# A change to a kernel

A Trainium2 kernel in Tile. Each change is traced through the code before it is run; then its result is given, and at the end why.

## The inputs

From the reference program:

~~~python
D_MODEL = 2048
BATCH = 1
SEQ = 256
DEPTH = 1
MIX_WIDTH = D_MODEL
POOL_WIDTH = MIX_WIDTH // 2
POOL_WINDOWS = (2, 4, 8, 16)
POOL_GROUP = POOL_WIDTH // len(POOL_WINDOWS)
ATTN_WIDTH = MIX_WIDTH - POOL_WIDTH
HEAD_DIM = 128
N_HEADS = ATTN_WIDTH // HEAD_DIM
DILATED_PATTERNS = ((128, 1), (512, 4), (2048, 16))
MAX_WINDOW = max(w for w, _ in DILATED_PATTERNS)
Q_BLOCK = 128
IN_WIDTH = POOL_WIDTH + 3 * ATTN_WIDTH
D_FF = 4 * D_MODEL
NORM_EPS = 1e-6
N_MEM = 256
D_MIX = D_MODEL
D_DELTA = D_MIX // 2
D_CONV = D_MIX - D_DELTA
DN_HEADS = 8
DN_HEAD_DIM = D_DELTA // DN_HEADS
DN_CONV_W = 4
DN_CHUNK = 64
CF_CONV_W = 31
XA_HEADS = 4
XA_HEAD_DIM = D_MODEL // XA_HEADS
D_FF_2 = 4 * D_MODEL
EPS = 1e-6
D_IN = 4 * D_DELTA + 2 * DN_HEADS + 2 * D_CONV
_drawn_inputs = setup_inputs
def setup_inputs(seed=0):
    out = dict(first_inputs(seed))
    for name, value in second_inputs(seed + 1).items():
        if name != "x":
            out[name + "_2"] = value
    return out
def setup_inputs(seed=0):
    import zlib
    import numpy as np
    out = dict(_drawn_inputs(seed))
    spreads = {}
    factors = {'norm_mix_g_2': 3.596,
     'dn_norm_g_2': 8.0,
     'cf_dw_b_2': 3.221,
     'cf_ln_g_2': 20.3,
     'cf_ln_b_2': 23.556,
     'norm_xa_g_2': 8.0,
     'norm_mem_g_2': 8.0,
     'norm_mlp_g_2': 12.62,
     'norm_final_g_2': 22.649}
    for name, (base, spread) in spreads.items():
        noise = np.random.default_rng([zlib.crc32(name.encode()), seed]).standard_normal(out[name].shape)
        drawn = base * np.exp(spread * noise) if base else spread * noise
        out[name] = __import__('jax').numpy.asarray(drawn.astype(out[name].dtype))
    for name, factor in factors.items():
        out[name] = (out[name] * factor).astype(out[name].dtype)
    return out
~~~

## The kernel

This version passes the check below. Parts that the changes do not touch are left out, as marked.

~~~python
import math
from contextlib import ExitStack
import numpy as np
import concourse.bacc as bacc
import concourse.bass as bass
import concourse.tile as tile
from concourse import mybir
from concourse.bass_utils import run_bass_kernel_spmd
F32 = mybir.dt.float32
F32R = mybir.dt.float32r
I32 = mybir.dt.int32
AF = mybir.ActivationFunctionType
ALU = mybir.AluOpType
AX = mybir.AxisListType
D = 2048
T = 256
KT = D // 128
EPS = 1e-6
HEADS = 8
WINDOWS = (2, 4, 8, 16)
# ... lines 21 to 26 stand in the diff
    ("g_fin", 16), ("g_mix2", 16), ("g_dn", 1), ("cf_b", 8), ("ln_g", 8), ("ln_b", 8),
    ("g_xa", 16), ("g_mem", 16), ("g_mlp2", 16), ("g_fin2", 16),
    ("dn_w", 96), ("cf_w", 248), ("a_log", 8), ("dt_bias", 8),
# ... lines 30 to 36 left out
CON_COLS = [
    ("ident", 128), ("dist", 384), ("logc", 384), ("tri", 128), ("mid", 128),
    ("after", 128), ("causal", 128), ("winv", 16),
# ... lines 40 to 46 left out
def shape_constants():
    p = np.arange(128)
    c = np.zeros((128, NCON), np.float32)
    def put(name, v):
        o, w = CON_OFF[name]
        c[:, o:o + w] = v
# ... lines 53 to 66 left out
def build(ctx, tc, a):
    nc = tc.nc
    PSUM = bass.MemoryType.PSUM
    cp = ctx.enter_context(tc.tile_pool(name="cp", bufs=1))
    wp = ctx.enter_context(tc.tile_pool(name="wp", bufs=3))
    p2 = ctx.enter_context(tc.tile_pool(name="p2", bufs=50))
    tp = ctx.enter_context(tc.tile_pool(name="tp", bufs=3))
    mm = ctx.enter_context(tc.tile_pool(name="mm", bufs=4, space=PSUM))
    sm = ctx.enter_context(tc.tile_pool(name="sm", bufs=4, space=PSUM))
    dp = ctx.enter_context(tc.tile_pool(name="dp", bufs=1, space=bass.MemoryType.DRAM))
    X = cp.tile([128, KT, T], F32, name="X")
    vec = cp.tile([128, NVEC], F32, name="vec")
    con = cp.tile([128, NCON], F32, name="con")
    ones = cp.tile([128, 1], F32, name="ones")
    avg = cp.tile([128, 128], F32, name="avg")
    def V(name, i=None, n=1):
        o, w = VEC_OFF[name]
        if i is None:
            return vec[:, o:o + w]
        return vec[:, o + i:o + i + n]
    def C(name):
        o, w = CON_OFF[name]
        return con[:, o:o + w]
    ident = C("ident")
    def big(dt=F32, name="b"):
        return p2.tile([128, 512], dt, name=name, tag="p2")
    class Packed:
        def __init__(self, n, name):
            self.t = [big(F32, name) for _ in range((n + 1) // 2)]
# ... lines 96 to 102 stand in the diff
        return tp.tile([128, w], F32, name=tag, tag=f"{tag}{w}", bufs=bufs)
    def psum(name="ps"):
        return sm.tile([128, 512], F32, name=name, tag="sm")
    def mul(out, x, y, eng=None):
        (eng or nc.vector).tensor_mul(out, x, y)
    def add(out, x, y, eng=None):
        (eng or nc.vector).tensor_add(out, x, y)
    def stt(out, x, s, y, op0, op1):
        nc.vector.scalar_tensor_tensor(out=out, in0=x, scalar=s, in1=y, op0=op0, op1=op1)
    def wload(src):
        raw = wp.tile([128, 1024], F32, name="raw", tag="raw", bufs=5)
        nc.sync.dma_start(out=raw, in_=src)
        hi = wp.tile([128, 1024], F32R, name="wH", tag="wH", bufs=3)
        nc.scalar.copy(hi, raw)
        lo = wp.tile([128, 1024], F32R, name="wL", tag="wL", bufs=3)
        nc.vector.tensor_sub(lo, raw, hi.bitcast(F32))
        return hi, lo
    def split(src, scale=None, name="a"):
        t = big(F32R, name)
        if scale is None:
            nc.scalar.copy(t[:, :256], src)
            nc.vector.tensor_sub(t[:, 256:], src, t[:, :256].bitcast(F32))
        else:
            nc.scalar.activation(t[:, :256], src, AF.Copy, scale=scale)
            stt(t[:, 256:], src, scale, t[:, :256].bitcast(F32), ALU.mult, ALU.subtract)
        return t
    def halves(ps, p=128):
        c = tmp("c")
        nc.scalar.copy(c[:p], ps[:p, 256:])
# ... lines 132 to 137 stand in the diff
            ps = {f: mm.tile([128, 512], F32, name="mm", tag="mm") for f in group}
            for kg in range(nkg):
                for f in group:
                    hi, lo = wload(W(f, kg))
                    for k in range(8):
                        x = at[kg * 8 + k]
                        first = kg == 0 and k == 0
                        last = kg == nkg - 1 and k == 7
                        w = slice(k * 128, k * 128 + 128)
                        nc.tensor.matmul(ps[f], lhsT=hi[:, w], rhs=x, start=first, stop=False)
                        nc.tensor.matmul(ps[f][:, :256], lhsT=lo[:, w], rhs=x[:, :256],
# ... lines 149 to 154 stand in the diff
            for kg in range(8):
                hi, lo = wload(W(n, kg))
                for k in range(2):
                    x = at[kg * 2 + k]
                    first = kg == 0 and k == 0
                    last = kg == 7 and k == 1
                    w = slice(k * 512, k * 512 + 512)
                    for t in range(2):
                        xh = x[:, t * 128:t * 128 + 128]
                        xl = x[:, 256 + t * 128:256 + t * 128 + 128]
# ... lines 165 to 172 stand in the diff
        nc.vector.tensor_scalar(out=ri, in0=v.bitcast(I32), scalar1=1, scalar2=None,
                                op0=ALU.logical_shift_right)
        nc.vector.tensor_scalar(out=ri, in0=ri, scalar1=-1, scalar2=RSQRT_SEED,
                                op0=ALU.mult, op1=ALU.add)
        h = tiny(w, "h")
        nc.vector.tensor_scalar(out=h, in0=v, scalar1=-0.5, scalar2=None, op0=ALU.mult)
        t = tiny(w, "t")
        for _ in range(3):
            mul(t, r, r)
            mul(t, t, h)
            stt(r, t, 1.5, r, ALU.add, ALU.mult)
        return r
    class Stat:
        def __init__(self):
            self.acc = long("acc")
            self.n = 0
        def add_sq(self, src, scale=1.0):
            if self.n == 0:
                nc.scalar.activation(self.acc, src, AF.Square, scale=scale)
            else:
                q = tmp("sq")
                nc.scalar.activation(q, src, AF.Square, scale=scale)
                add(self.acc, self.acc, q, nc.gpsimd)
            self.n += 1
        def mean(self, n, eps=EPS):
            ps = psum()
            for t in range(2):
                nc.tensor.matmul(ps[:, t:t + 1], lhsT=self.acc[:, t * 128:t * 128 + 128], rhs=ones,
                                 start=True, stop=True)
            v = tiny(2, "v")
            nc.vector.tensor_scalar(out=v, in0=ps[:, :2], scalar1=1.0 / n, scalar2=eps,
                                    op0=ALU.mult, op1=ALU.add)
            return v
        def rstd(self, n):
            return rsqrt(self.mean(n), 2)
    def bcast(r):
        ps = psum()
        for t in range(2):
            nc.tensor.matmul(ps[:, t * 128:t * 128 + 128], lhsT=r[:, t:t + 1].to_broadcast([128, 128]),
                             rhs=ident, start=True, stop=True)
        b = long("rb")
        nc.scalar.copy(b, ps[:, :256])
        return b
# ... lines 216 to 226 left out
    at = [in_stage(k, V("g_mix", k), st) for k in range(KT)]
    r1 = st.rstd(D)
    r1b = bcast(r1)
# ... lines 230 to 235 left out
    def evac_u(f, ps):
# ... lines 237 to 255 left out
        if f % 2 == 1:
            for o in range(2):
# ... lines 258 to 262 left out
                nc.scalar.activation(yp[i], po[:, :256], AF.Copy, scale=V("pool_scale", i))
                stp.add_sq(yp[i])
            dcur.clear()
    gemm_f(lambda f, kg: a["w_in_f"][f, kg], [[f] for f in range(8)], at, evac_u)
    vt = [[None, None], [None, None]]
    def evac_v(n, t, ps):
        vt[t][n] = big(F32, "v")
        nc.scalar.activation(vt[t][n], ps, AF.Copy, scale=r1[:, t:t + 1])
    gemm_t(lambda n, kg: a["w_in_t"][n, kg], range(2), at, evac_v)
    ymix = [None] * 16
    def norm_out(raw, gname, st, base):
        rb = bcast(st.rstd(1024))
        for i in range(8):
            y = tmp("t")
            stt(y, raw[i], V(gname, i), rb, ALU.mult, ALU.mult)
            ymix[base + i] = split(y)
    norm_out(yp, "g_pool", stp, 0)
# ... lines 280 to 285 stand in the diff
        stt(t, C("dist"), -SLOPES[h], C("logc"), ALU.mult, ALU.add)
        ps = psum()
        nc.tensor.matmul(ps[:, :128], lhsT=q[:, :128], rhs=k[:, :128], start=True, stop=True)
        nc.tensor.matmul(ps[:, 128:384], lhsT=q[:, 128:], rhs=k, start=True, stop=True)
        stt(t, ps[:, :384], 128.0 ** -0.5, t, ALU.mult, ALU.add)
        m = tiny(2, "m")
        nc.vector.reduce_max(m[:, 0:1], t[:, :128], axis=AX.X)
        nc.vector.reduce_max(m[:, 1:2], t[:, 128:], axis=AX.X)
        nm = tiny(2, "nm")
        nc.vector.tensor_scalar(out=nm, in0=m, scalar1=-1.0, scalar2=None, op0=ALU.mult)
        p = big(F32, "ap")[:, :384]
        l = tiny(2, "l")
        nc.scalar.activation(p[:, :128], t[:, :128], AF.Exp, bias=nm[:, 0:1], accum_out=l[:, 0:1])
        nc.scalar.activation(p[:, 128:], t[:, 128:], AF.Exp, bias=nm[:, 1:2], accum_out=l[:, 1:2])
# ... lines 300 to 310 stand in the diff
        nc.tensor.matmul(po[:, 128:256], lhsT=vt[1][h // 4][:, c], rhs=pts[:, 256:], start=False, stop=True)
        nc.scalar.copy(ya[h], po[:, :256])
        sta.add_sq(ya[h])
    def evac_qk(f, ps):
        h, is_k = f % 8, f >= 16
        s = halves(ps)
        if not is_k:
            qk[h] = big(F32, "qk")
# ... lines 319 to 327 stand in the diff
    def residual(gain, rb=None, after=None):
        st = Stat()
        nxt = [None] * KT
        def evac(f, ps):
            s = halves(ps)
            if rb is not None:
                mul(s, s, rb)
            add(X[:, f, :], X[:, f, :], s)
            if gain is not None:
                nxt[f] = split(X[:, f, :], gain(f))
            st.add_sq(X[:, f, :])
            if after is not None:
                after(f)
        return evac, nxt, st
    ev, at, st = residual(lambda f: V("g_mlp", f))
    gemm_f(lambda f, kg: a["w_out_f"][f, kg], SPLIT4, ymix, ev)
    def mlp(w1, w2, at, st, gain, after=None):
        r = st.rstd(D)
        rr = tiny(2, "rr")
        mul(rr, r, r)
# ... lines 348 to 367 left out
    mul(gg, V("g_fin"), V("g_mix2"))
    stg = Stat()
    at, st = mlp("w_up_f", "w_down_f", at, st, lambda f: gg[:, f:f + 1],
                 lambda f: stg.add_sq(X[:, f, :], V("g_fin", f)))
    r1 = st.rstd(D)
    m2 = stg.mean(D, 0.0)
    v2 = tiny(2, "v2")
    mul(v2, r1, r1)
    mul(v2, v2, m2)
    nc.vector.tensor_scalar(out=v2, in0=v2, scalar1=EPS, scalar2=None, op0=ALU.add)
    r2 = rsqrt(v2, 2)
    mul(r2, r2, r1)
    r1b = bcast(r1)
    cb = bcast(r2)
    half_w = cp.tile([128, 345], F32, name="half_w")
    o = VEC_OFF["dn_w"][0]
    nc.vector.tensor_scalar(out=half_w[:, :344], in0=vec[:, o:o + 344], scalar1=0.5, scalar2=None,
                            op0=ALU.mult)
    nc.vector.tensor_scalar(out=half_w[:, 344:345], in0=V("g_dn"), scalar1=0.5, scalar2=None,
                            op0=ALU.mult)
# ... lines 388 to 412 stand in the diff
        return x.rearrange("p (t h) -> p t h", t=2)
    def ts(out, x, s1, s2, o0, o1=None):
        if o1 is None:
# ... lines 416 to 516 stand in the diff
            nc.tensor.matmul(sc[:, t * 256:t * 256 + 256], lhsT=kq[h][:, t * 128:t * 128 + 128],
# ... lines 518 to 526 stand in the diff
        x = tmp("xc")
        mul(x, s, cb, nc.gpsimd)
        yv = tmp("yc")
        nc.scalar.activation(yv, x, AF.Copy, scale=half_w[:, f * 4 + 3:f * 4 + 4])
        for j in range(1, 4):
            stt(yv[:, j:], x[:, :256 - j], half_w[:, f * 4 + 3 - j:f * 4 + 4 - j], yv[:, j:],
                ALU.mult, ALU.add)
        th = tmp("th")
        nc.scalar.activation(th, yv, AF.Tanh)
        if kind == 0:
            kq[h] = big(F32, "kq")
            out = kq[h][:, 256:]
# ... lines 539 to 559 stand in the diff
                nc.scalar.dma_start(
                    out=db[i, b * 4:b * 4 + 4].rearrange("u s c -> s u c"),
                    in_=MT[b].rearrange("p (u c) -> p u c", u=4)[32 * i:32 * i + 32, :, 32 * i:32 * i + 32])
        tb = wp.tile([64, 1024], F32, name="tb", tag="raw", bufs=5)
        nc.scalar.dma_start(out=tb, in_=db.rearrange("i u s c -> (i u) (s c)"))
        xb = wp.tile([64, 1024], F32, name="xb", tag="raw", bufs=5)
        nc.gpsimd.memset(xb, 0.0)
# ... lines 567 to 605 stand in the diff
                                     start=True, stop=True)
# ... lines 607 to 623 stand in the diff
                                 rhs=xt[64:128, u, 64:128], start=True, stop=True)
# ... lines 625 to 661 stand in the diff
        F = rsqrt(so, 2)
# ... lines 663 to 676 stand in the diff
        mul(x, s, cb, nc.gpsimd)
# ... lines 678 to 725 stand in the diff
    def evac_vm(n, t, ps):
# ... lines 727 to 756 stand in the diff
    sx = tiny(2, "sx")
    ts(sx, rx, 512.0 ** -0.5, None, ALU.mult)
# ... lines 759 to 764 stand in the diff
        for t in range(2):
            ps = psum()
            for j in range(4):
                nc.tensor.matmul(ps[:, :256], lhsT=qx[4 * h + j][:, t * 128:t * 128 + 128], rhs=km[4 * h + j],
                                 start=j == 0, stop=j == 3)
            m = tiny(1, "xm")
            nc.vector.reduce_max(m, ps[:, :256], axis=AX.X)
            mul(m, m, nsx[:, t:t + 1])
            l = tiny(1, "xl")
            pt_ = p[:, t * 256:t * 256 + 256]
# ... lines 775 to 780 stand in the diff
                nc.tensor.transpose(pp[:, m_ * 256 + t * 128:m_ * 256 + t * 128 + 128],
# ... lines 782 to 787 stand in the diff
                nc.tensor.matmul(po[:, :256], lhsT=vm[m_][h][:, j * 128:j * 128 + 128],
                                 rhs=pT[:, m_ * 256:m_ * 256 + 256], start=m_ == 0, stop=m_ == 1)
            xo[4 * h + j] = split(po[:, :256])
    def evac_q(f, ps):
        c = tmp("c")
        nc.scalar.copy(c, ps[:, 256:])
        if f % 2 == 0:
            qx[f] = big(F32, "qx")
            qx[f + 1] = qx[f][:, 256:]
# ... lines 797 to 804 stand in the diff
    rb = bcast(st.rstd(D))
    for f in range(16):
        o = tmp("t")
        stt(o, X[:, f, :], V("g_fin2", f), rb, ALU.mult, ALU.mult)
# ... lines 809 to 822 left out
def arrange(i):
# ... lines 824 to 839 left out
    return {
        "xT": feat(i["x"][0]),
        "memT": feat(i["mem_2"][0]).reshape(128, KT * T),
        "vec": np.ascontiguousarray(np.concatenate([parts[n] for n, _ in VEC_COLS], axis=1)),
# ... lines 844 to 850 left out
        "w_ba": np.ascontiguousarray(
            w_in2[:, 4096:4112].reshape(KT, 128, 16).transpose(1, 0, 2)).reshape(128, 256),
# ... lines 853 to 858 left out
def kernel(**inputs):
    arrays = arrange(inputs)
    nc = bacc.Bacc("TRN2", target_bir_lowering=False, num_devices=1)
# ... lines 862 to 868 stand in the diff
    o = r.results[0]["out"]
    return np.ascontiguousarray(o.transpose(1, 0, 2).reshape(D, T).T).reshape(1, T, D)
~~~

## The check

Each version is built for the chip and then run in the instruction-level simulator with its race detector on. The run must end, and the outputs must be finite and agree with the reference within bounds. A version can fail by a data race, a semaphore race, a deadlock, NaN or inf, wrong values, a read of memory that it has not written, or a refusal by the build. The simulator fills memory that was never written with NaN and refuses most reads of bytes that still belong to an earlier tile. Tile gives a tile its slot at its first write; tiles of one tag take their slots in the order in which the code first writes them, while other ready work may be reordered; a deadlock over slots is found when the kernel is built.

## Change 1, to the kernel above

~~~diff
--- before.py
+++ after.py
@@ -21,6 +21,7 @@
 PATTERNS = ((128, 1), (512, 4), (2048, 16))
 SLOPES = [2.0 ** (-8.0 * (h + 1) / HEADS) for h in range(HEADS)]
 NEG = -1.0e30
+NT = 14
 RSQRT_SEED = 0x5F3759DF
 VEC_COLS = [
     ("g_mix", 16), ("pool_scale", 8), ("g_pool", 8), ("g_attn", 8), ("g_mlp", 16),
@@ -96,7 +97,7 @@
         def __getitem__(self, i):
             return self.t[i // 2][:, (i % 2) * 256:(i % 2) * 256 + 256]
     def tmp(name="t", w=256, dt=F32):
-        return tp.tile([128, w], dt, name=name, tag="t", bufs=20)
+        return tp.tile([128, w], dt, name=name, tag="t", bufs=NT)
     def long(name):
         return tp.tile([128, 256], F32, name=name, tag="long", bufs=8)
     def tiny(w, tag="y", bufs=8):
@@ -132,6 +133,30 @@
         s = tmp("s")
         add(s[:p], ps[:p, :256], c[:p])
         return s
+    class Queue:
+        def __init__(self, width):
+            self.width, self.todo, self.active = width, [], []
+        def put(self, task):
+            self.todo.append(task)
+        def step(self):
+            while self.todo and len(self.active) < self.width:
+                if self.todo[0] is None:
+                    if self.active:
+                        break
+                    self.todo.pop(0)
+                    continue
+                self.active.append(self.todo.pop(0))
+            for g in list(self.active):
+                if next(g, STOP) is STOP:
+                    self.active.remove(g)
+        def drain(self):
+            while self.todo or self.active:
+                self.step()
+    STOP = object()
+    queues = []
+    def pump():
+        for q in queues:
+            q.step()
     def gemm_f(W, groups, at, evac):
         nkg = len(at) // 8
         for group in groups:
@@ -149,6 +174,7 @@
                                          start=False, stop=last)
             for f in group:
                 evac(f, ps[f])
+                pump()
     def gemm_t(W, ns, at, evac):
         for n in ns:
             ps = [mm.tile([128, 512], F32, name="mt", tag="mm") for _ in range(2)]
@@ -165,8 +191,11 @@
                         nc.tensor.matmul(ps[t], lhsT=xh, rhs=hi[:, w], start=first, stop=False)
                         nc.tensor.matmul(ps[t], lhsT=xh, rhs=lo[:, w], start=False, stop=False)
                         nc.tensor.matmul(ps[t], lhsT=xl, rhs=hi[:, w], start=False, stop=last)
+                if kg % 2 == 1 and kg < 7:
+                    pump()
             for t in range(2):
                 evac(n, t, ps[t])
+            pump()
     def rsqrt(v, w):
         r = tiny(w, "r")
         ri = r.bitcast(I32)
@@ -280,6 +309,8 @@
     qk = {}
     ya = Packed(8, "ya")
     sta = Stat()
+    attn_q = Queue(2)
+    queues.append(attn_q)
     def attention(h):
         q, k = qk[h][:, :256], qk[h][:, 256:]
         t = big(F32, "at")[:, :384]
@@ -300,11 +331,13 @@
         nc.vector.reciprocal(l, l)
         nc.scalar.activation(p[:, :128], p[:, :128], AF.Copy, scale=l[:, 0:1])
         nc.scalar.activation(p[:, 128:], p[:, 128:], AF.Copy, scale=l[:, 1:2])
+        yield
         pt = psum()
         for j in range(3):
             nc.tensor.transpose(pt[:, j * 128:j * 128 + 128], p[:, j * 128:j * 128 + 128], ident)
         pts = big(F32, "apt")[:, :384]
         nc.vector.tensor_copy(pts, pt[:, :384])
+        yield
         c = slice((h % 4) * 128, (h % 4) * 128 + 128)
         po = psum()
         nc.tensor.matmul(po[:, :256], lhsT=vt[0][h // 4][:, c], rhs=pts[:, :256], start=True, stop=False)
@@ -319,9 +352,10 @@
         o = 256 if is_k else 0
         mul(qk[h][:, o:o + 256], s, r1b)
         if is_k:
-            attention(h)
+            attn_q.put(attention(h))
     order = [[f] for h in range(8) for f in (8 + h, 16 + h)]
     gemm_f(lambda f, kg: a["w_in_f"][f, kg], order, at, evac_qk)
+    attn_q.drain()
     norm_out(ya, "g_attn", sta, 8)
     SPLIT4 = [[0, 1, 2, 3]] + [[f] for f in range(4, 16)]
     ALLF = [[f] for f in range(16)]
@@ -388,25 +422,6 @@
     hln = cp.tile([128, 16], F32, name="hln")
     o = VEC_OFF["ln_g"][0]
     nc.vector.tensor_scalar(out=hln, in0=vec[:, o:o + 16], scalar1=0.5, scalar2=None, op0=ALU.mult)
-    wba = tmp("wba")
-    nc.sync.dma_start(out=wba, in_=a["w_ba"])
-    wbaH = tmp("wbaH", dt=F32R)
-    nc.scalar.copy(wbaH, wba)
-    wbaL = tmp("wbaL", dt=F32R)
-    nc.vector.tensor_sub(wbaL, wba, wbaH.bitcast(F32))
-    ps = mm.tile([128, 512], F32, name="mba", tag="mm")
-    for k in range(KT):
-        w = slice(k * 16, k * 16 + 16)
-        nc.tensor.matmul(ps[:16], lhsT=wbaH[:, w], rhs=at[k], start=k == 0, stop=False)
-        nc.tensor.matmul(ps[:16, :256], lhsT=wbaL[:, w], rhs=at[k][:, :256], start=False, stop=k == KT - 1)
-    s = halves(ps, 16)
-    baT = tmp("t")
-    mul(baT[:16], s[:16], cb[:16])
-    ps = psum()
-    for t in range(2):
-        nc.tensor.transpose(ps[:, t * 16:t * 16 + 16], baT[:16, t * 128:t * 128 + 128], ident[:16, :16])
-    ba = cp.tile([128, 2, 16], F32, name="ba")
-    nc.vector.tensor_copy(ba, ps[:, :32].rearrange("p (t c) -> p t c", t=2))
     def keep(name, w=16):
         return cp.tile([128, w], F32, name=name)
     def v28(x):
@@ -416,101 +431,116 @@
             nc.vector.tensor_scalar(out=out, in0=x, scalar1=s1, scalar2=None, op0=o0)
         else:
             nc.vector.tensor_scalar(out=out, in0=x, scalar1=s1, scalar2=s2, op0=o0, op1=o1)
-    beta = keep("beta")
-    nc.scalar.activation(v28(beta), ba[:, :, 0:8], AF.Tanh, scale=0.5)
-    ts(beta, beta, 0.5, 0.5, ALU.mult, ALU.add)
-    y = keep("y")
-    for t in range(2):
-        add(y[:, t * 8:t * 8 + 8], ba[:, t, 8:16], V("dt_bias"))
-    e = keep("e")
-    nc.scalar.activation(e, y, AF.Abs)
-    nc.scalar.activation(e, e, AF.Exp, scale=-1.0)
-    z = keep("z")
-    ts(z, e, 2.0, None, ALU.add)
-    nc.vector.reciprocal(z, z)
-    mul(z, z, e)
-    z2 = keep("z2")
-    mul(z2, z, z)
-    pl = keep("pl")
-    ts(pl, z2, 1.0 / 17.0, 1.0 / 15.0, ALU.mult, ALU.add)
-    for n in (13, 11, 9, 7, 5, 3, 1):
-        mul(pl, pl, z2)
-        ts(pl, pl, 1.0 / n, None, ALU.add)
-    mul(pl, pl, z)
-    ts(y, y, 0.0, None, ALU.max)
-    stt(y, pl, 2.0, y, ALU.mult, ALU.add)
-    ea = keep("ea", 8)
-    nc.scalar.activation(ea, V("a_log"), AF.Exp)
-    gl = keep("gl")
-    for t in range(2):
-        stt(gl[:, t * 8:t * 8 + 8], y[:, t * 8:t * 8 + 8], -1.0, ea, ALU.mult, ALU.mult)
-    ps = psum()
-    nc.tensor.matmul(ps[:, 0:16], lhsT=C("mid"), rhs=gl, start=True, stop=True)
-    nc.tensor.matmul(ps[:, 16:32], lhsT=C("tri"), rhs=gl, start=True, stop=True)
-    nc.tensor.matmul(ps[:, 32:48], lhsT=C("after"), rhs=gl, start=True, stop=True)
-    gmid = keep("gmid")
-    nc.vector.tensor_copy(gmid, ps[:, 0:16])
-    eg = keep("eg", 32)
-    nc.scalar.activation(eg, ps[:, 16:48], AF.Exp)
+    wba = tmp("wba")
+    nc.sync.dma_start(out=wba, in_=a["w_ba"])
+    wb = big(F32R, "wb").rearrange("p (k c) -> p k c", k=KT)
+    w3 = wba.rearrange("p (k c) -> p k c", k=KT)
+    nc.scalar.copy(wb[:, :, 0:16], w3)
+    nc.vector.tensor_sub(wb[:, :, 16:32], w3, wb[:, :, 0:16].bitcast(F32))
+    ps = mm.tile([128, 512], F32, name="mba", tag="mm")
+    for k in range(KT):
+        nc.tensor.matmul(ps[:16], lhsT=wb[:, k, 0:16], rhs=at[k], start=k == 0, stop=False)
+        nc.tensor.matmul(ps[:16, :256], lhsT=wb[:, k, 16:32], rhs=at[k][:, :256], start=False,
+                         stop=k == KT - 1)
+    s = halves(ps, 16)
+    baT = tmp("t")
+    mul(baT[:16], s[:16], cb[:16])
+    beta, gmid, eg = keep("beta"), keep("gmid"), keep("eg", 32)
     Dt = [big(F32, "Dt") for _ in range(4)]
-    for b in range(4):
+    def gates():
         ps = psum()
-        for j in range(4):
-            u = b * 4 + j
-            nc.tensor.matmul(ps[:, j * 128:j * 128 + 128],
-                             lhsT=gmid[:, u:u + 1].to_broadcast([128, 128]), rhs=ident,
-                             start=True, stop=True)
-        for j in range(4):
-            u = b * 4 + j
-            c = slice(j * 128, j * 128 + 128)
-            stt(Dt[b][:, c], ps[:, c], gmid[:, u:u + 1], C("causal"), ALU.subtract, ALU.add)
-        nc.scalar.activation(Dt[b], Dt[b], AF.Exp)
-    kq = {}
-    vT = Packed(8, "vT")
-    vtok = {}
-    rqk = keep("rqk", 32)
+        for t in range(2):
+            nc.tensor.transpose(ps[:, t * 16:t * 16 + 16], baT[:16, t * 128:t * 128 + 128], ident[:16, :16])
+        ba = keep("ba", 32)
+        nc.vector.tensor_copy(ba, ps[:, :32])
+        b3 = ba.rearrange("p (t c) -> p t c", t=2)
+        nc.scalar.activation(v28(beta), b3[:, :, 0:8], AF.Tanh, scale=0.5)
+        ts(beta, beta, 0.5, 0.5, ALU.mult, ALU.add)
+        y, e, z, z2, pl, gl = (keep(n) for n in ("y", "e", "z", "z2", "pl", "gl"))
+        for t in range(2):
+            add(y[:, t * 8:t * 8 + 8], b3[:, t, 8:16], V("dt_bias"))
+        nc.scalar.activation(e, y, AF.Abs)
+        nc.scalar.activation(e, e, AF.Exp, scale=-1.0)
+        ts(z, e, 2.0, None, ALU.add)
+        nc.vector.reciprocal(z, z)
+        mul(z, z, e)
+        mul(z2, z, z)
+        ts(pl, z2, 1.0 / 17.0, 1.0 / 15.0, ALU.mult, ALU.add)
+        for n in (13, 11, 9, 7, 5, 3, 1):
+            mul(pl, pl, z2)
+            ts(pl, pl, 1.0 / n, None, ALU.add)
+        mul(pl, pl, z)
+        ts(y, y, 0.0, None, ALU.max)
+        stt(y, pl, 2.0, y, ALU.mult, ALU.add)
+        ea = keep("ea", 8)
+        nc.scalar.activation(ea, V("a_log"), AF.Exp)
+        for t in range(2):
+            stt(gl[:, t * 8:t * 8 + 8], y[:, t * 8:t * 8 + 8], -1.0, ea, ALU.mult, ALU.mult)
+        yield
+        ps = psum()
+        nc.tensor.matmul(ps[:, 0:16], lhsT=C("mid"), rhs=gl, start=True, stop=True)
+        nc.tensor.matmul(ps[:, 16:32], lhsT=C("tri"), rhs=gl, start=True, stop=True)
+        nc.tensor.matmul(ps[:, 32:48], lhsT=C("after"), rhs=gl, start=True, stop=True)
+        nc.vector.tensor_copy(gmid, ps[:, 0:16])
+        nc.scalar.activation(eg, ps[:, 16:48], AF.Exp)
+        for b in (0, 2, 1, 3):
+            if b < 2:
+                yield
+            ps = psum()
+            for j in range(4):
+                u = b * 4 + j
+                nc.tensor.matmul(ps[:, j * 128:j * 128 + 128],
+                                 lhsT=gmid[:, u:u + 1].to_broadcast([128, 128]), rhs=ident,
+                                 start=True, stop=True)
+            for j in range(4):
+                u = b * 4 + j
+                c = slice(j * 128, j * 128 + 128)
+                stt(Dt[b][:, c], ps[:, c], gmid[:, u:u + 1], C("causal"), ALU.subtract, ALU.add)
+            nc.scalar.activation(Dt[b], Dt[b], AF.Exp)
+    delta_q = Queue(3)
+    queues.append(delta_q)
+    delta_q.put(gates())
+    def rescale():
+        for f in range(16):
+            stt(X[:, f, :], X[:, f, :], V("g_fin", f), r1b, ALU.mult, ALU.mult)
+            if f % 2:
+                yield
+    kq, vT = {}, {}
     MT = [big(F32, "MT") for _ in range(4)]
     AT = [big(F32, "AT") for _ in range(4)]
     kd = [big(F32, "kd") for _ in range(2)]
-    bk = keep("bk")
-    bk2 = keep("bk2")
-    nk = keep("nk")
-    kds = keep("kds", 8)
     vtk = [big(F32, "vtk") for _ in range(4)]
+    hs = [keep(f"hs{h}") for h in range(8)]
     def U(tiles, u):
         return tiles[u // 4][:, (u % 4) * 128:(u % 4) * 128 + 128]
     def unit(h, t):
         return t * 8 + h
     def prep(h):
+        pv = psum()
+        for t in range(2):
+            nc.tensor.transpose(pv[:, t * 128:t * 128 + 128], vT[h][:, t * 128:t * 128 + 128], ident)
         ps = psum()
-        for j in range(2):
-            for t in range(2):
-                nc.tensor.transpose(ps[:, j * 256 + t * 128:j * 256 + t * 128 + 128],
-                                    kq[h][:, j * 256 + t * 128:j * 256 + t * 128 + 128], ident)
+        for j in range(4):
+            nc.tensor.transpose(ps[:, j * 128:j * 128 + 128], kq[h][:, j * 128:j * 128 + 128], ident)
         ss = tiny(4, "ss")
-        for j in range(2):
-            for t in range(2):
-                q = tmp("sqt", 128)
-                nc.scalar.activation(q, ps[:, j * 256 + t * 128:j * 256 + t * 128 + 128], AF.Square,
-                                     accum_out=ss[:, j * 2 + t:j * 2 + t + 1])
+        for j in range(4):
+            q = tmp("sqt", 128)
+            nc.scalar.activation(q, ps[:, j * 128:j * 128 + 128], AF.Square, accum_out=ss[:, j:j + 1])
         ts(ss, ss, EPS, None, ALU.add)
         r = rsqrt(ss, 4)
-        nc.vector.tensor_copy(rqk.rearrange("p (j t h) -> p j t h", j=2, t=2)[:, :, :, h],
-                              r.rearrange("p (j t) -> p j t", j=2))
-        rk = r[:, 0:2]
-        hb = v28(beta)[:, :, h]
-        hbk, hbk2, hnk = v28(bk)[:, :, h], v28(bk2)[:, :, h], v28(nk)[:, :, h]
-        mul(hbk, hb, rk)
-        mul(hbk2, hbk, rk)
-        mul(hnk, ss[:, 0:2], rk)
-        mul(kds[:, h:h + 1], rk[:, 0:1], eg[:, 16 + h:17 + h])
-        nc.scalar.activation(U(kd, h), ps[:, 0:128], AF.Copy, scale=kds[:, h:h + 1])
-        pv = psum()
-        for t in range(2):
-            nc.tensor.transpose(pv[:, t * 128:t * 128 + 128], vT[h][:, t * 128:t * 128 + 128], ident)
-        for t in range(2):
-            u = unit(h, t)
-            nc.scalar.activation(U(vtk, u), pv[:, t * 128:t * 128 + 128], AF.Copy, scale=nk[:, u:u + 1])
+        H = hs[h]
+        nc.vector.tensor_copy(H[:, 0:4], r)
+        mul(H[:, 4:6], v28(beta)[:, :, h], r[:, 0:2])
+        mul(H[:, 6:8], H[:, 4:6], r[:, 0:2])
+        mul(H[:, 8:10], ss[:, 0:2], r[:, 0:2])
+        mul(H[:, 10:11], r[:, 0:1], eg[:, 16 + h:17 + h])
+        ts(H[:, 11:12], eg[:, 8 + h:9 + h], -1.0, None, ALU.mult)
+        ts(H[:, 12:14], r[:, 2:4], 128.0 ** -0.5, None, ALU.mult)
+        nc.scalar.activation(U(kd, h), ps[:, 0:128], AF.Copy, scale=H[:, 10:11])
+        for t in range(2):
+            nc.scalar.activation(U(vtk, unit(h, t)), pv[:, t * 128:t * 128 + 128], AF.Copy,
+                                 scale=H[:, 8 + t:9 + t])
+        yield
         sc = psum()
         view = kq[h].rearrange("p (j c) -> p j c", j=2)
         for t in range(2):
@@ -518,9 +548,8 @@
                              rhs=view[:, :, t * 128:t * 128 + 128], start=True, stop=True)
         for t in range(2):
             u = unit(h, t)
-            stt(U(MT, u), sc[:, t * 256:t * 256 + 128], bk2[:, u:u + 1], U(Dt, u), ALU.mult, ALU.mult)
-            stt(U(AT, u), sc[:, t * 256 + 128:t * 256 + 256], rqk[:, u:u + 1], U(Dt, u),
-                ALU.mult, ALU.mult)
+            stt(U(MT, u), sc[:, t * 256:t * 256 + 128], H[:, 6 + t:7 + t], U(Dt, u), ALU.mult, ALU.mult)
+            stt(U(AT, u), sc[:, t * 256 + 128:t * 256 + 256], H[:, t:t + 1], U(Dt, u), ALU.mult, ALU.mult)
     def evac_qkv(f, ps):
         kind, h = f // 8, f % 8
         s = halves(ps)
@@ -539,21 +568,19 @@
         elif kind == 1:
             out = kq[h][:, :256]
         else:
-            out = vT[h]
+            out = vT[h] = tp.tile([128, 256], F32, name="vT", tag="vT", bufs=3)
         stt(out, th, 1.0, yv, ALU.add, ALU.mult)
         if kind == 2:
-            prep(h)
+            delta_q.put(prep(h))
     gemm_f(lambda f, kg: a["w_qkvz_f"][f, kg], [[j * 8 + h] for h in range(8) for j in range(3)],
            at, evac_qkv)
-    for f in range(16):
-        stt(X[:, f, :], X[:, f, :], V("g_fin", f), r1b, ALU.mult, ALU.mult)
-    XA = [big(F32, "XA") for _ in range(4)]
+    XA = [big(F32, "XA") for _ in range(2)]
     XB = [big(F32, "XB") for _ in range(4)]
-    uu = [big(F32, "uu") for _ in range(4)]
+    ymix = [None] * 16
+    zs = Packed(8, "zs")
     def invert():
-        for i in range(4):
-            nc.gpsimd.memset(XA[i], 0.0)
-            nc.gpsimd.memset(XB[i], 0.0)
+        for x in XA + XB:
+            nc.gpsimd.memset(x, 0.0)
         db = dp.tile([4, 16, 32, 32], F32, name="db")
         for i in range(4):
             for b in range(4):
@@ -567,39 +594,46 @@
         nc.gpsimd.memset(xb[:, 0:1024:33], 1.0)
         t3 = tb.rearrange("p (s c) -> p s c", s=32)
         x3 = xb.rearrange("p (c s) -> p c s", c=32)
+        yield
         for j in range(31):
             n = 31 - j
-            w = tp.tile([64, 256], F32, name="fs", tag="t", bufs=20)
+            w = tp.tile([64, 256], F32, name="fs", tag="t", bufs=NT)
             w3 = w[:, :n * (j + 1)].rearrange("p (i s) -> p i s", i=n)
             mul(w3, t3[:, j, j + 1:32].unsqueeze(2).to_broadcast([64, n, j + 1]),
                 x3[:, j, 0:j + 1].unsqueeze(1).to_broadcast([64, n, j + 1]))
             nc.vector.tensor_sub(x3[:, j + 1:32, 0:j + 1], x3[:, j + 1:32, 0:j + 1], w3)
+            if j % 8 == 7:
+                yield
         dx = dp.tile([4, 16, 32, 32], F32, name="dx")
         nc.scalar.dma_start(out=dx.rearrange("i u c s -> (i u) (c s)"), in_=xb)
+        xav = [x.rearrange("p (u s) -> p u s", u=8) for x in XA]
+        xbv = [x.rearrange("p (u s) -> p u s", u=4) for x in XB]
         for i in range(4):
+            o = (i % 2) * 32
+            for b in range(2):
+                nc.scalar.dma_start(out=xav[b][32 * i:32 * i + 32, :, o:o + 32],
+                                    in_=dx[i, b * 8:b * 8 + 8].rearrange("u c s -> c u s"))
+        for i in range(4):
+            o = (i % 2) * 32
             for b in range(4):
-                nc.scalar.dma_start(
-                    out=XA[b].rearrange("p (u s) -> p u s", u=4)[32 * i:32 * i + 32, :, 32 * i:32 * i + 32],
-                    in_=dx[i, b * 4:b * 4 + 4].rearrange("u c s -> c u s"))
+                nc.vector.transpose(xbv[b][32 * i:32 * i + 32, :, 32 * i:32 * i + 32],
+                                    xav[b // 2][32 * i:32 * i + 32, (b % 2) * 4:(b % 2) * 4 + 4, o:o + 32])
+        yield
         for b in range(4):
-            nc.vector.transpose(XB[b], XA[b])
-        for b in range(4):
-            v = lambda t: t.rearrange("p (u c) -> p u c", u=4)
-            mt, xa, xt = v(MT[b]), v(XA[b]), v(XB[b])
-            lo_, hi_ = (0, 64), (32, 96)
+            mt, xt = MT[b].rearrange("p (u c) -> p u c", u=4), xbv[b]
+            xa = xav[b // 2][:, (b % 2) * 4:(b % 2) * 4 + 4, :]
+            pairs = ((0, 32), (64, 96))
             p1 = psum()
-            for k in range(2):
-                l, g = lo_[k], hi_[k]
+            for l, g in pairs:
                 for u in range(4):
                     nc.tensor.matmul(p1[g:g + 32, u * 32:u * 32 + 32], lhsT=mt[l:l + 32, u, g:g + 32],
-                                     rhs=xa[l:l + 32, u, l:l + 32], start=True, stop=True)
+                                     rhs=xa[l:l + 32, u, 0:32], start=True, stop=True)
             P = tmp("ip")
-            for k in range(2):
-                g = hi_[k]
+            for l, g in pairs:
                 nc.scalar.copy(P[g:g + 32, :128], p1[g:g + 32, :128])
+            yield
             p2_ = psum()
-            for k in range(2):
-                l, g = lo_[k], hi_[k]
+            for l, g in pairs:
                 for u in range(4):
                     c = slice(u * 32, u * 32 + 32)
                     nc.tensor.matmul(p2_[g:g + 32, c], lhsT=xt[g:g + 32, u, g:g + 32], rhs=P[g:g + 32, c],
@@ -607,17 +641,18 @@
                     c2 = slice(128 + u * 32, 128 + u * 32 + 32)
                     nc.tensor.matmul(p2_[l:l + 32, c2], lhsT=P[g:g + 32, c], rhs=xt[g:g + 32, u, g:g + 32],
                                      start=True, stop=True)
-            for k in range(2):
-                l, g = lo_[k], hi_[k]
-                pv = p2_.rearrange("p (x u c) -> p x u c", x=4, u=4)
-                ts(xa[g:g + 32, :, l:l + 32], pv[g:g + 32, 0], -1.0, None, ALU.mult)
+            pv = p2_.rearrange("p (x u c) -> p x u c", x=4, u=4)
+            for l, g in pairs:
+                ts(xa[g:g + 32, :, 0:32], pv[g:g + 32, 0], -1.0, None, ALU.mult)
                 ts(xt[l:l + 32, :, g:g + 32], pv[l:l + 32, 1], -1.0, None, ALU.mult)
+            yield
             p3 = psum()
             for u in range(4):
                 nc.tensor.matmul(p3[64:128, u * 64:u * 64 + 64], lhsT=mt[0:64, u, 64:128],
                                  rhs=xa[0:64, u, 0:64], start=True, stop=True)
             P = tmp("ip")
             nc.scalar.copy(P[64:128], p3[64:128, :256])
+            yield
             p4 = psum()
             for u in range(4):
                 nc.tensor.matmul(p4[0:64, u * 64:u * 64 + 64], lhsT=P[64:128, u * 64:u * 64 + 64],
@@ -625,37 +660,38 @@
             ts(xt[0:64, :, 64:128], p4[0:64, :256].rearrange("p (u c) -> p u c", u=4), -1.0, None, ALU.mult)
     def chain(h):
         u0, u1 = unit(h, 0), unit(h, 1)
+        H = hs[h]
         ps = psum()
         nc.tensor.matmul(ps[:, :128], lhsT=U(XB, u0), rhs=U(vtk, u0), start=True, stop=True)
-        ts(U(uu, u0), ps[:, :128], bk[:, u0:u0 + 1], None, ALU.mult)
+        W = big(F32, "W")
+        U0, S, ot = W[:, 0:128], W[:, 128:256], W[:, 256:512]
+        R, U1 = U0, S
+        nc.scalar.activation(U0, ps[:, :128], AF.Copy, scale=H[:, 4:5])
+        yield
         s1 = psum()
-        nc.tensor.matmul(s1[:, :128], lhsT=U(kd, h), rhs=U(uu, u0), start=True, stop=True)
-        S = tmp("S", 128)
-        nc.scalar.copy(S, s1[:, :128])
-        o = psum()
-        nc.tensor.matmul(o[:, :128], lhsT=U(AT, u0), rhs=U(uu, u0), start=True, stop=True)
+        nc.tensor.matmul(s1[:, :128], lhsT=U(kd, h), rhs=U0, start=True, stop=True)
+        nc.tensor.matmul(s1[:, 128:256], lhsT=U(AT, u0), rhs=U0, start=True, stop=True)
+        nc.vector.tensor_copy(S, s1[:, :128])
+        nc.scalar.copy(ot[:, :128], s1[:, 128:256])
+        yield
         zq = psum()
         nc.tensor.matmul(zq[:, :128], lhsT=kq[h][:, 128:256], rhs=S, start=True, stop=True)
         nc.tensor.matmul(zq[:, 128:256], lhsT=kq[h][:, 384:512], rhs=S, start=True, stop=True)
-        neg = tiny(1, "neg")
-        ts(neg, eg[:, u1:u1 + 1], -1.0, None, ALU.mult)
-        R = tmp("R", 128)
-        stt(R, zq[:, :128], neg, U(vtk, u1), ALU.mult, ALU.add)
-        oq = tmp("oq", 128)
-        nc.scalar.activation(oq, zq[:, 128:256], AF.Copy, scale=eg[:, u1:u1 + 1])
+        stt(R, zq[:, :128], H[:, 11:12], U(vtk, u1), ALU.mult, ALU.add)
+        nc.scalar.activation(ot[:, 128:], zq[:, 128:256], AF.Copy, scale=eg[:, u1:u1 + 1])
+        yield
         ps = psum()
         nc.tensor.matmul(ps[:, :128], lhsT=U(XB, u1), rhs=R, start=True, stop=True)
-        ts(U(uu, u1), ps[:, :128], bk[:, u1:u1 + 1], None, ALU.mult)
-        nc.tensor.matmul(o[:, 128:256], lhsT=U(AT, u1), rhs=U(uu, u1), start=True, stop=True)
-        ot = tmp("ot", 256)
-        nc.scalar.copy(ot[:, :128], o[:, :128])
-        add(ot[:, 128:], o[:, 128:256], oq)
+        nc.scalar.activation(U1, ps[:, :128], AF.Copy, scale=H[:, 5:6])
+        yield
+        o = psum()
+        nc.tensor.matmul(o[:, :128], lhsT=U(AT, u1), rhs=U1, start=True, stop=True)
+        add(ot[:, 128:], o[:, :128], ot[:, 128:])
         so = tiny(2, "so")
         for t in range(2):
             q = tmp("sqt", 128)
             nc.scalar.activation(q, ot[:, t * 128:t * 128 + 128], AF.Square, accum_out=so[:, t:t + 1])
-        rq = tiny(2, "rq")
-        ts(rq, rqk.rearrange("p (j t h) -> p j t h", j=2, t=2)[:, 1, :, h], 128.0 ** -0.5, None, ALU.mult)
+        rq = H[:, 12:14]
         mul(so, so, rq)
         mul(so, so, rq)
         ts(so, so, 1.0 / 128.0, EPS, ALU.mult, ALU.add)
@@ -663,14 +699,13 @@
         mul(F, F, rq)
         for t in range(2):
             ts(ot[:, t * 128:t * 128 + 128], ot[:, t * 128:t * 128 + 128], F[:, t:t + 1], None, ALU.mult)
+        yield
         pt = psum()
         for t in range(2):
             nc.tensor.transpose(pt[:, t * 128:t * 128 + 128], ot[:, t * 128:t * 128 + 128], ident)
         yo = tmp("t")
         stt(yo, pt[:, :256], half_w[:, 344:345], zs[h], ALU.mult, ALU.mult)
         ymix[h] = split(yo)
-    ymix = [None] * 16
-    zs = Packed(8, "zs")
     def evac_z(f, ps):
         s = halves(ps)
         x = tmp("xc")
@@ -678,48 +713,100 @@
         th = tmp("th")
         nc.scalar.activation(th, x, AF.Tanh, scale=0.5)
         stt(zs[f - 24], th, 1.0, x, ALU.add, ALU.mult)
-    invert()
+    delta_q.drain()
+    delta_q.width = 1
+    delta_q.put(invert())
     gemm_f(lambda f, kg: a["w_qkvz_f"][f, kg], [[f] for f in range(24, 32)], at, evac_z)
-    for h in range(8):
-        chain(h)
-    cy = Packed(8, "cy")
-    cc = {}
+    gemm_at = at
+    cy, cin = Packed(8, "cy"), Packed(8, "cin")
     lsum = long("lsum")
-    def conv(i, x):
-        yv = cy[i]
-        w = lambda j: half_w[:, 96 + i * 31 + j:96 + i * 31 + j + 1]
-        nc.scalar.activation(yv, x, AF.Identity, scale=w(30), bias=V("cf_b", i))
-        for sft in range(1, 31):
-            stt(yv[:, sft:], x[:, :256 - sft], w(30 - sft), yv[:, sft:], ALU.mult, ALU.add)
+    stl = Stat()
+    conv_q = Queue(1)
+    queues.append(conv_q)
+    def conv(i):
+        x, y = cin[i], cy[i]
+        w = lambda j: half_w[:, 96 + i * 31 + 30 - j:96 + i * 31 + 30 - j + 1]
+        nc.scalar.activation(y, x, AF.Identity, scale=w(0), bias=V("cf_b", i))
+        z = tp.tile([128, 256], F32, name="cz", tag="cz", bufs=2)
+        nc.gpsimd.memset(z[:, :1], 0.0)
+        nc.scalar.activation(z[:, 1:], x[:, :255], AF.Copy, scale=w(1))
+        k = 2
+        for step in range(10):
+            if step < 9:
+                p = tmp("cp")
+                nc.scalar.activation(p[:, k:], x[:, :256 - k], AF.Copy, scale=w(k))
+                add(z[:, k:], z[:, k:], p[:, k:], nc.gpsimd)
+                k += 1
+            for _ in range(2):
+                stt(y[:, k:], x[:, :256 - k], w(k), y[:, k:], ALU.mult, ALU.add)
+                k += 1
+            if step % 2:
+                yield
+        assert k == 31
+        add(y, y, z)
         if i == 0:
-            nc.gpsimd.tensor_copy(lsum, yv)
+            nc.gpsimd.tensor_copy(lsum, y)
         else:
-            add(lsum, lsum, yv, nc.gpsimd)
+            add(lsum, lsum, y, nc.gpsimd)
+    def layer_norm():
+        ps = psum()
+        nc.tensor.matmul(ps[:, :256], lhsT=avg, rhs=lsum, start=True, stop=True)
+        mu = long("mu")
+        nc.scalar.copy(mu, ps[:, :256])
+        for i in range(8):
+            nc.vector.tensor_sub(cy[i], cy[i], mu)
+            stl.add_sq(cy[i])
+            if i % 2:
+                yield
+        yield
+        lb = bcast(stl.rstd(1024))
+        for i in range(8):
+            yv = tmp("yc")
+            mul(yv, cy[i], lb)
+            w = tmp("xc")
+            nc.scalar.activation(w, yv, AF.Identity, scale=hln[:, i:i + 1], bias=hln[:, 8 + i:9 + i])
+            th = tmp("th")
+            nc.scalar.activation(th, w, AF.Tanh)
+            q = tmp("t")
+            stt(q, th, 1.0, w, ALU.add, ALU.mult)
+            ymix[8 + i] = split(q)
+            if i % 2:
+                yield
     def evac_glu(f, ps):
         i = f % 8
         s = halves(ps)
         if f < 8:
-            x = tmp("xg")
-            mul(x, s, cb)
-            cc[i] = x
+            mul(cin[i], s, cb)
             return
         x = tmp("xc")
         mul(x, s, cb, nc.gpsimd)
         th = tmp("th")
         nc.scalar.activation(th, x, AF.Tanh, scale=0.5)
-        c = tmp("cin")
-        stt(c, th, 1.0, cc[i], ALU.add, ALU.mult)
-        conv(i, c)
+        stt(cin[i], th, 1.0, cin[i], ALU.add, ALU.mult)
+        conv_q.put(conv(i))
+    mt = [None] * 16
+    stm = Stat()
+    def mem_prep():
+        for c in range(4):
+            raw = wp.tile([128, 1024], F32, name="raw", tag="raw", bufs=5)
+            nc.sync.dma_start(out=raw, in_=a["memT"][:, c * 1024:c * 1024 + 1024])
+            for j in range(4):
+                src = raw[:, j * 256:j * 256 + 256]
+                mt[c * 4 + j] = split(src, V("g_mem", c * 4 + j))
+                stm.add_sq(src)
+                if j % 2:
+                    yield
+    delta_q.drain()
+    delta_q.width = 4
+    for h in range(8):
+        delta_q.put(chain(h))
+    conv_q.put(rescale())
+    delta_q.put(mem_prep())
     gemm_f(lambda f, kg: a["w_glu_f"][f, kg], [[f] for i in range(8) for f in (i, 8 + i)], at, evac_glu)
-    mt = []
-    stm = Stat()
-    for c in range(4):
-        raw = wp.tile([128, 1024], F32, name="raw", tag="raw", bufs=5)
-        nc.sync.dma_start(out=raw, in_=a["memT"][:, c * 1024:c * 1024 + 1024])
-        for j in range(4):
-            src = raw[:, j * 256:j * 256 + 256]
-            mt.append(split(src, V("g_mem", c * 4 + j)))
-            stm.add_sq(src)
+    delta_q.drain()
+    conv_q.put(None)
+    conv_q.put(layer_norm())
+    conv_q.width = 2
     rm = stm.rstd(D)
     rmb = bcast(rm)
     vm = [[None] * 4 for _ in range(2)]
@@ -727,30 +814,12 @@
         vm[t][n] = big(F32, "vm")
         nc.scalar.activation(vm[t][n], ps, AF.Copy, scale=rm[:, t:t + 1])
     gemm_t(lambda n, kg: a["xa_wv_t"][n, kg], range(4), mt, evac_vm)
-    ps = psum()
-    nc.tensor.matmul(ps[:, :256], lhsT=avg, rhs=lsum, start=True, stop=True)
-    mu = long("mu")
-    nc.scalar.copy(mu, ps[:, :256])
-    stl = Stat()
-    for i in range(8):
-        nc.vector.tensor_sub(cy[i], cy[i], mu)
-        stl.add_sq(cy[i])
-    lb = bcast(stl.rstd(1024))
-    for i in range(8):
-        yv = tmp("yc")
-        mul(yv, cy[i], lb)
-        w = tmp("xc")
-        nc.scalar.activation(w, yv, AF.Identity, scale=hln[:, i:i + 1], bias=hln[:, 8 + i:9 + i])
-        th = tmp("th")
-        nc.scalar.activation(th, w, AF.Tanh)
-        q = tmp("t")
-        stt(q, th, 1.0, w, ALU.add, ALU.mult)
-        ymix[8 + i] = split(q)
     km = Packed(16, "km")
     def evac_km(f, ps):
         s = halves(ps)
         mul(km[f], s, rmb)
     gemm_f(lambda f, kg: a["xa_wk_f"][f, kg], ALLF, mt, evac_km)
+    conv_q.drain()
     ev, at, st = residual(lambda f: V("g_xa", f))
     gemm_f(lambda f, kg: a["w_out2_f"][f, kg], SPLIT4, ymix, ev)
     rx = st.rstd(D)
@@ -759,6 +828,8 @@
     nsx = tiny(2, "nsx")
     ts(nsx, sx, -1.0, None, ALU.mult)
     qx = {}
+    xa_q = Queue(2)
+    queues.append(xa_q)
     xo = [None] * 16
     def xattn(h):
         p = big(F32, "xp")
@@ -775,6 +846,7 @@
             nc.scalar.activation(pt_, ps[:, :256], AF.Exp, scale=sx[:, t:t + 1], bias=m, accum_out=l)
             nc.vector.reciprocal(l, l)
             ts(pt_, pt_, l, None, ALU.mult)
+            yield
         pp = psum()
         for t in range(2):
             for m_ in range(2):
@@ -782,6 +854,7 @@
                                     p[:, t * 256 + m_ * 128:t * 256 + m_ * 128 + 128], ident)
         pT = big(F32, "xpT")
         nc.vector.tensor_copy(pT, pp)
+        yield
         for j in range(4):
             po = psum()
             for m_ in range(2):
@@ -797,8 +870,9 @@
             qx[f] = qx[f][:, :256]
         add(qx[f], ps[:, :256], c)
         if f % 4 == 3:
-            xattn(f // 4)
+            xa_q.put(xattn(f // 4))
     gemm_f(lambda f, kg: a["xa_wq_f"][f, kg], ALLF, at, evac_q)
+    xa_q.drain()
     ev, at, st = residual(lambda f: V("g_mlp2", f))
     gemm_f(lambda f, kg: a["xa_wo_f"][f, kg], SPLIT4, xo, ev)
     _, st = mlp("mlp1_f", "mlp2_f", at, st, None)
@@ -862,7 +936,7 @@
     aps = {n: nc.dram_tensor(n, v.shape, mybir.dt.from_np(v.dtype), kind="ExternalInput").ap()
            for n, v in arrays.items()}
     aps["out"] = nc.dram_tensor("out", (128, KT, T), F32, kind="ExternalOutput").ap()
-    with tile.TileContext(nc) as tc:
+    with tile.TileContext(nc, schedule_with_timeline_sim=True) as tc:
         with ExitStack() as ctx:
             build(ctx, tc, aps)
     r = run_bass_kernel_spmd(nc, [arrays], core_ids=[0])
~~~

### Trace

1. Hunks in order.
- `NT = 14`: tag `t` goes from 20 to 14 slots, the `fs` tile included.
- `Queue`, `pump()`: generators stepped after each `gemm_f` evacuation, and 4 times per `n` in `gemm_t`.
- `attention`, `xattn`: yields added; drained before `norm_out` and `xa_wo_f`.
- `w_ba` split into one `p2` tile `wb` [128,16,32]; the gate code becomes `gates()`.
- `prep`: per-head scalars in `hs[h]`; `vT` gets tag `vT`, 3 slots.
- `invert`: `XA` shrinks to 2 tiles of 8 units × 64 columns; 16 sliced `nc.vector.transpose` calls.
- `chain`: `U0`, `S`, `ot`, `R`, `U1` share one `p2` tile `W`.
- `rescale`, `conv` (tag `cz`, 2 slots; `cin`), `layer_norm`, `mem_prep` queued.
- `schedule_with_timeline_sim=True`.

2. Is `Dt` read before it is written? Pump 1 writes `beta` and `gl`. Pump 2 writes `gmid` and `eg`, then yields at `b=0`. Pump 3 follows evacuation f=16, which puts `prep(0)`: `gates` writes `Dt[0]`, `Dt[2]`, and `prep(0)` reads `beta` and `eg`. At pump 4 `gates` writes `Dt[1]`, `Dt[3]`, and `prep(0)` reads units 0 and 8, in `Dt[0]` and `Dt[2]`. `vT[h]` is read in the pump right after its write, so 3 slots suffice.

3. Do the `H` columns match the old scalars? `kq` holds k in 0:256 and q in 256:512, so `r[:,0:2]` is k and `r[:,2:4]` is q. Old `rqk[:,u]` is `H[:,t]`, `bk` is 4:6, `bk2` is 6:8, `nk` is 8:10, `kds` is 10. `neg` used `eg[:,u1]` with u1 = 8+h, now column 11. `rq` is 12:14. All fourteen are written before the yield in `prep`; columns 14:16 are never read.

4. `wb`: `lhsT=wb[:,k,0:16]` and `wb[:,k,16:32]` are the hi and lo parts of columns 16k..16k+15 of `wba`, both written just above, both float32r in SBUF.

5. Is the packed `XA` read correctly? Block i lands in partitions 32i, columns `o=(i%2)*32`.
- l=0 and l=64 are i=0 and i=2, `o=0`, matching `xa[l:l+32,u,0:32]`.
- Rows g=32, 96 hold their diagonal in 32:64, so the write `xa[g:g+32,:,0:32]` fills the free half.
- `xa[0:64,u,0:64]` also reads rows 0:32, columns 32:64, zero from `memset(x, 0.0)`.
- For b=3, `xav[1][:,4:8]` is units 12..15, loaded from `dx[i,8:16]`.

6. The sliced transpose: input and output are both [32,4,32], same start partition, SBUF to SBUF. The Trainium skill, "VectorE: DVE Perf Modes", says this engine transposes independent 32×32 blocks; here each unit is one such block. Off-diagonal parts of `XB` were transposed zeros and are now the memset zeros. Whether the builder takes a 3-D strided view the Trainium skill does not say.

7. Does the aliasing in `W` lose data? `U0` is read by both `s1` matmuls; `R` overwrites it one step later. `S` is read by both `zq` matmuls; `U1` overwrites it in the following step. These are write-after-read pairs on one tile, which Tile orders. `ot[:,128:]` is written from `zq` and then gets `o[:,:128]` added: the old `o + oq`. `s1` is read by VectorE and ScalarE in one bank; the Trainium skill, "PSUM — Partial Sum Buffer", calls that a collision when concurrent, and Tile serializes two engines on one bank of a tile.

8. `conv` taps: `w(j)` is old `w(30-j)`, the weight for shift j. Shift 0 goes to `y`, shift 1 to `z` with column 0 zeroed. Step 0 covers 2, 3, 4; step 8 covers 26, 27, 28; step 9 covers 29, 30; `k == 31`. `p` is read only over the `[:, k:]` just written.

9. Is `lsum` added to before its copy? `rescale` takes pumps 1..9 of the glu gemm at width 1, and `conv(0)` takes 10..15. `conv_q.width = 2` comes after that gemm, so the copy is first. With width 2, two `z` tiles are live in 2 slots. The `None` entry holds `layer_norm` until `conv(7)` ends, at pump 23 after the glu gemm. `conv_q.drain()` precedes `residual`, so `X` is rescaled and `ymix[8:16]` filled in time. `stm.rstd` follows `delta_q.drain()`.

10. Do the 50 `p2` slots run out?
- qkv gemm: `at` 16, `Dt` 4, `MT` 4, `AT` 4, `kd` 2, `vtk` 4, `kq` 8 = 42.
- z gemm: `Dt` freed, plus `XA` 2, `XB` 4, `zs` 4 = 48.
- glu pump 1: 16+4+2+4+4+8+4 = 42, plus one `cin` tile and 4 `W` = 47. At pump 3 `kq[0..3]` free. By pump 7 two `zs` tiles and tiles 0 and 2 of `AT`, `vtk`, `XB` are free too. `mem_prep` starts at pump 13 with the chains finished; pump 15 holds 16+8+4+1+6 = 35.
- km gemm: `layer_norm` splits at pumps 29..32. At 29: `ymix` 8, `mt` 16, `vm` 8, `km` 7, `cy` 4 = 43, then 45, freeing a `cy` tile. Pump 30 peaks at 46, pump 31 at 48, pump 32 at no more than 49.
- attention: 16+4+8+4 = 32 plus a few per head. xattn peaks near 39.
The highest count leaves one slot spare.

11. Other tags. Every `sm` tile is read before the yield that follows it; `prep` holds two of 4. Pumps inside `gemm_t` use `sm` banks only, so the open groups in `mm` keep their written-bits. `tb` and `xb` hold 2 of 5 `raw` slots across yields, leaving 3 for `wload`. Tag `long` holds at most about five of 8 (`cb` or `r1b`, `lsum`, `acc`, `rmb`, `mu`, `lb`). Across yields tag `t` holds only `P`, and `baT` until pump 1; the long-lived `cc[i]` is gone. The use of `tmp` in `evac_u` and `mlp` is left out.

12. Space: tag `t` −6 KiB, `vT` +3, `cz` +2, `hs` 512 bytes against about 350 removed from `cp`. The total does not grow.

13. The new context option changes only the order among ready work; its handling in the builder is not printed.

14. Weighing: no printed line gives a certain fault. Open are a refusal of the sliced transpose or of the new option, and a slot shortage in unseen code at 14 slots. The riskiest new access is `xa[0:64,u,0:64]` on the packed `XA`, closed by `for x in XA + XB: nc.gpsimd.memset(x, 0.0)`; the tightest count is 49 of 50. The version is expected to pass.

Verdict before the run: it passes the check (chance of passing: 69 in 100).

### Result

The version passed the check.

## Why change 1 passed

A near version deadlocked:

~~~text
DeadlockException: Deadlock detected!
Tile cz_14181 (needed by I-14182, InstMemset from kernel.py::725) is waiting for a slot of tag 'cz' (without tag= or offset=, a tile's tag is its name) of pool 'tp' (bufs=2); all of that tag's slots are held by cz_13479, cz_14042.
Tile hs_9948 (needed by I-10490, InstTensorScalarPtr from kernel.py::426) is waiting for a slot of tag 'hs' (without tag= or offset=, a tile's tag is its name) of pool 'cp' (bufs=1); all of that tag's slots are held by hs_9947.
Tile ps_10684 (needed by I-10685, InstMatmult from kernel.py::518) is waiting for a slot of tag 'sm' of pool 'sm' (bufs=4); all of that tag's slots are held by ps_10452, ps_10455, ps_10555, ps_10681.
[cut]
~~~

From that version to this one:

~~~diff
--- before.py
+++ after.py
@@ -141,4 +141,9 @@
         def step(self):
             while self.todo and len(self.active) < self.width:
+                if self.todo[0] is None:
+                    if self.active:
+                        break
+                    self.todo.pop(0)
+                    continue
                 self.active.append(self.todo.pop(0))
             for g in list(self.active):
@@ -479,6 +484,7 @@
         nc.vector.tensor_copy(gmid, ps[:, 0:16])
         nc.scalar.activation(eg, ps[:, 16:48], AF.Exp)
-        for b in range(4):
-            yield
+        for b in (0, 2, 1, 3):
+            if b < 2:
+                yield
             ps = psum()
             for j in range(4):
@@ -505,5 +511,5 @@
     kd = [big(F32, "kd") for _ in range(2)]
     vtk = [big(F32, "vtk") for _ in range(4)]
-    hs = [keep("hs") for _ in range(8)]
+    hs = [keep(f"hs{h}") for h in range(8)]
     def U(tiles, u):
         return tiles[u // 4][:, (u % 4) * 128:(u % 4) * 128 + 128]
@@ -574,5 +580,5 @@
     zs = Packed(8, "zs")
     def invert():
-        for x in XB:
+        for x in XA + XB:
             nc.gpsimd.memset(x, 0.0)
         db = dp.tile([4, 16, 32, 32], F32, name="db")
@@ -799,4 +805,5 @@
     gemm_f(lambda f, kg: a["w_glu_f"][f, kg], [[f] for i in range(8) for f in (i, 8 + i)], at, evac_glu)
     delta_q.drain()
+    conv_q.put(None)
     conv_q.put(layer_norm())
     conv_q.width = 2
~~~

The fragile place is `hs`, the per-head scalars that `prep(h)` writes and `chain(h)` reads two gemms later. `keep` allocates from `cp`, which has `bufs=1`. The message states the rule: without `tag=` or `offset=`, a tile's tag is its name, and the tiles of a tag share that tag's slots.

The near version had `hs = [keep("hs") for _ in range(8)]`: eight tiles on one slot. The message shows `hs_9948` waiting for the slot held by `hs_9947`. Tiles of one tag are first written in the order of the code, so the holder is `hs[0]`, last read in `chain(0)`. That needs `XB` from `invert`, which needs `MT` from all eight `prep` calls, and `prep(1)` cannot fill `MT` without writing `hs[1]`. The cycle holds on every schedule. Tile found it while building, so no program reached a chip. The waits on `cz` and `sm` are likely downstream of it: the `cz` tile and the `psum()` calls are not among the lines that differ. The other differing lines close faults that the printed message does not report: `prep(0)` reading `Dt[2]` before its write, the unwritten part of `XA`, and `layer_norm` starting beside `conv(7)`.

In this version `hs = [keep(f"hs{h}") for h in range(8)]` gives eight names, so eight tags with one slot each, 64 bytes per partition apiece. No `prep` waits on a `chain`. The old `rqk`, `bk`, `bk2`, `nk` and `kds` were single tiles holding all heads, each under its own name, so the earlier kernel had no such wait.

The trace in hindsight. No step checked the deciding line: step 3 matched the `H` columns and step 12 summed 512 bytes, but step 11 never counted slots for `hs` in `cp` with `bufs=1`. Step 10 is false in "leaves one slot spare" and step 14 in "49 of 50": the 16 `mt` tiles are last read by the matmuls for `f` = 15, before pump 32, so that pump holds at most 33. The highest count is 48, reached in the z gemm, two slots spare. Steps 11 and 13 rested on left-out lines; step 6 left the strided transpose open. The result settles that the build accepts the sliced transpose and the new option, and that 14 slots of tag `t` suffice.

To carry over. When a change creates tiles in a loop from a pool with `bufs=1` and no `tag=` or `offset=`, check that each tile has its own name; otherwise find the last reader of the first tile and see whether it depends on the writer of the second.
